# A change to a kernel

A Trainium2 kernel in raw Bass. Each change is traced through the code before it is run; then its result is given, and at the end why.

## The inputs

From the reference program:

~~~python
D_MODEL = 1024
BATCH = 1
SEQ = 512
DEPTH = 2
CTX_LEN = 256
GRID_W = 64
HEAD_DIM = 64
ROPE_PAIRS = HEAD_DIM // 4
ROPE_BASE = 10000.0
EPS = 1e-6
N_MOD = 6
NA_HEADS = 4
NA_WIN_ROWS = 8
NA_WIN_COLS = 16
NA_QBLK_W = 16
NA_KBAND_W = 32
DIFF_HEADS = 4
DIFF_QK_DIM = HEAD_DIM
DIFF_V_DIM = 2 * HEAD_DIM
DENSE_QBLOCK = 128
SWA_HEADS = 4
SWA_KV_HEADS = 2
SWA_GROUP = SWA_HEADS // SWA_KV_HEADS
SWA_WINDOW = 128
SWA_BLOCK = 128
N_BRANCH = 3
Q_NA = NA_HEADS * HEAD_DIM
Q_DIFF = DIFF_HEADS * 2 * DIFF_QK_DIM
Q_SWA = SWA_HEADS * HEAD_DIM
K_NA = NA_HEADS * HEAD_DIM
K_DIFF = DIFF_HEADS * 2 * DIFF_QK_DIM
K_SWA = SWA_KV_HEADS * HEAD_DIM
V_NA = NA_HEADS * HEAD_DIM
V_DIFF = DIFF_HEADS * DIFF_V_DIM
V_SWA = SWA_KV_HEADS * HEAD_DIM
O_NA = V_NA
O_DIFF = V_DIFF
O_SWA = SWA_HEADS * HEAD_DIM
Q_W = Q_NA + Q_DIFF + Q_SWA
K_W = K_NA + K_DIFF + K_SWA
KV_W = K_W + V_NA + V_DIFF + V_SWA
GATE_W = N_BRANCH * D_MODEL
IN_W = Q_W + KV_W + GATE_W
N_EXPERTS = 16
EC_CAPACITY = 2
def setup_inputs(seed: int = 0) -> dict:
    key = jax.random.key(seed)
    ks = jax.random.split(key, 22)
    D = D_MODEL
    def nrm(k, shape, s):
        return jax.random.normal(k, shape, jnp.float32) * s
    return {
        "x": nrm(ks[0], (BATCH, SEQ, D), 1.0),
        "c": nrm(ks[1], (BATCH, D), 1.0),
        "ctx": nrm(ks[2], (BATCH, CTX_LEN, D), 1.0),
        "c_ctx": nrm(ks[3], (D,), 1.0),
        "w_mod": nrm(ks[4], (DEPTH, D, N_MOD * D), 0.5 * D ** -0.5),
        "b_mod": nrm(ks[5], (DEPTH, N_MOD * D), 0.01),
        "norm1_g": 1.0 + nrm(ks[6], (DEPTH, D), 0.01),
        "w_in": nrm(ks[7], (DEPTH, D, IN_W), D ** -0.5),
        "na_rpb": nrm(ks[8], (DEPTH, NA_HEADS, 2 * NA_WIN_ROWS - 1, 2 * NA_WIN_COLS - 1), 0.1),
        "diff_lambda": nrm(ks[9], (DEPTH, 4, DIFF_QK_DIM), 0.1),
        "diff_subln_g": 1.0 + nrm(ks[10], (DEPTH, DIFF_V_DIM), 0.01),
        "swa_sink": nrm(ks[11], (DEPTH, SWA_HEADS), 0.5),
        "w_branch_na": nrm(ks[12], (DEPTH, O_NA, D), O_NA ** -0.5),
        "w_branch_diff": nrm(ks[13], (DEPTH, O_DIFF, D), O_DIFF ** -0.5),
        "w_branch_swa": nrm(ks[14], (DEPTH, O_SWA, D), O_SWA ** -0.5),
        "w_out": nrm(ks[15], (DEPTH, D, D), D ** -0.5),
        "norm2_g": 1.0 + nrm(ks[16], (DEPTH, D), 0.01),
        "w_router": nrm(ks[17], (DEPTH, D, N_EXPERTS), D ** -0.5),
        "w_expert_gate": nrm(ks[18], (DEPTH, N_EXPERTS, D, EXPERT_FF), D ** -0.5),
        "w_expert_up": nrm(ks[19], (DEPTH, N_EXPERTS, D, EXPERT_FF), D ** -0.5),
        "w_expert_down": nrm(ks[20], (DEPTH, N_EXPERTS, EXPERT_FF, D), EXPERT_FF ** -0.5),
        "final_g": 1.0 + nrm(ks[21], (D,), 0.01),
    }
def setup_inputs(seed=0):
    import zlib
    import numpy as np
    out = dict(_drawn_inputs(seed))
    spreads = {}
    factors = {'b_mod': 4.301,
     'norm1_g': 8.0,
     'na_rpb': 8.0,
     'diff_lambda': 6.9,
     'diff_subln_g': 8.0,
     'swa_sink': 8.0,
     'norm2_g': 7.622,
     'final_g': 5.479}
    for name, (base, spread) in spreads.items():
        noise = np.random.default_rng([zlib.crc32(name.encode()), seed]).standard_normal(out[name].shape)
        drawn = base * np.exp(spread * noise) if base else spread * noise
        out[name] = __import__('jax').numpy.asarray(drawn.astype(out[name].dtype))
    for name, factor in factors.items():
        out[name] = (out[name] * factor).astype(out[name].dtype)
    return out
~~~

## The kernel

This version passes the check below. Parts that the changes do not touch are left out, as marked.

~~~python
import math
from contextlib import ExitStack
import numpy as np
import concourse.bass as bass
from concourse import mybir
D = 1024
KD = D // 128
NC_, NL = 256, 512
NT = NC_ + NL
DEPTH = 2
# ... lines 11 to 16 stand in the diff
SCALE = 64 ** -0.5
EPS = 1e-6
FF_HALF = 512
MOD_SLOTS, QK_SLOTS, V_SLOTS, MERGE_SLOTS, OUT_SLOTS, MOE_SLOTS = 24, 8, 4, 16, 4, 12 * NE
QK0 = MOD_SLOTS
V0 = QK0 + QK_SLOTS
MERGE0 = V0 + V_SLOTS
OUT0 = MERGE0 + MERGE_SLOTS
MOE0 = OUT0 + OUT_SLOTS
LAYER_SLOTS = MOE0 + MOE_SLOTS
TOTAL_SLOTS = DEPTH * LAYER_SLOTS
O_BMOD, O_G1, O_G2, O_SUBG, O_LAM, O_SINK, O_WR = 0, 48, 56, 64, 192, 448, 452
# ... lines 29 to 34 stand in the diff
def unit_list():
    units = []
    for h in range(4):
        units.append(("na", h // 2, 8 + h // 2, 64 * h, 64 * h, h, None))
    for h in range(4):
        units.append(("diff", 2 + h, 10 + h, 256 + 128 * h, 256 + 128 * h, None, None))
    for j in range(2):
        for kv in range(2):
            head = 2 * kv + j
# ... lines 44 to 50 stand in the diff
    UNITS = unit_list()
    MAPS = [(u, half) for u in range(N_UNITS) for half in ((0, 1) if UNITS[u][0] == "diff" else (None,))]
    FIRST_MAP = [min(n for n, (v, _) in enumerate(MAPS) if v == u) for u in range(N_UNITS)]
# ... lines 54 to 72 stand in the diff
        mod = sb("mod", [128, 48, 2])
        amp = sb("amp", [128, 2, KD, 2])
# ... lines 75 to 82 stand in the diff
        sink8, ssq, rms4, rr4, zero_col = tiny[:, 68:72], tiny[:, 72:76], tiny[:, 76:80], tiny[:, 80:84], tiny[:, 84:85]
        def carve(at, *dims):
            n = int(np.prod(dims))
            assert at + n <= ARENA, (at, n)
            flat = arena[:, at:at + n]
            if len(dims) == 2:
                flat = flat.rearrange("p (a b) -> p a b", a=dims[0])
            return flat, at + n
# ... lines 91 to 95 left out
        o_tok, _ = carve(a_o, D)
        rope, a1 = carve(a_p, 2, NL)
        rot, a1 = carve(a1, NL)
        col_mask, _ = carve(a1, GRID_W)
        sq, a1 = carve(0, 2, NT)
        rstd, a1 = carve(a1, NT)
        xr, a1 = carve(a1, 2, NT)
        c_pad, a1 = carve(a1, KD, 32)
# ... lines 104 to 112 stand in the diff
        work_e, a1 = carve(a1, NT)
        pos_e, a1 = carve(a1, NT)
        mask_e, a1 = carve(a1, NT)
        zero_e, a1 = carve(a1, NT)
        best, a1 = carve(a1, 8)
        ex_t, a1 = carve(a1, 6, NE)
        red_t, a1 = carve(a1, 2, 6)
        aff_t, a1 = carve(a1, 6, NE)
        pos_t, a_s = carve(a1, 6, NE + 4)
        sel, a1 = carve(a_s, 4, 128)
        selw, a1 = carve(a1, 4, 128)
        selc, a1 = carve(a1, 2, 128)
        selcw, a1 = carve(a1, 2, 128)
        selw_t, a1 = carve(a1, NL)
        selcw_t, a1 = carve(a1, NC_)
        xs, a1 = carve(a1, KD, 128)
        xsc, a1 = carve(a1, KD, 128)
        silu, a1 = carve(0, 2, NT)
        hid, a1 = carve(a1, 2, NT)
        hid_t, a1 = carve(a1, 2, NT)
        y_pair, a1 = carve(a1, D)
        y_ctx, a1 = carve(a1, D)
        PS = [ctx.enter_context(nc.psum_tensor(f"PS{i}", [128, 1024], f32)) for i in range(4)]
        rpb_scr = [nc.dram_tensor(f"rpb_scr{L}", (60, 64, 128), f32, kind="Internal").ap() for L in range(DEPTH)]
        x_scr = nc.dram_tensor("x_scr", (128, KD, NT), f32, kind="Internal").ap()
        slot_loaded, slot_done = [sem(f"slot_loaded{s}") for s in range(RING)], sem("slot_done")
        consts_in, x_in_s, x_saved, out_done = sem("consts_in"), sem("x_in_s"), sem("x_saved"), sem("out_done")
        pad_zeroed = sem("pad_zeroed")
        small_in_s, rpb_in_s, rpb_out, bias_in, rope_in_s, x_back = (
            sems("small_in"), sems("rpb_in"), sems("rpb_out"), sems("bias_in"), sems("rope_in"), sems("x_back"))
        c_zeroed, c_ready, mod_ev, mod_tr, mod_done = (
            sems("c_zeroed"), sems("c_ready"), sems("mod_ev"), sems("mod_tr"), sems("mod_done"))
        NORMS = 2 * DEPTH + 1
        sq_done, sum_done, rms_done, xr_done, h_done = (
            sem("sq_done"), sem("sum_done"), sem("rms_done"), sem("xr_done"), sem("h_done"))
        consts_set = sem("consts_set")
        lam_in, lam_exp = sems("lam_in"), sems("lam_exp")
        qk_ev, rope_done, v_mm, v_ev, bias_done = (
            sems("qk_ev"), sems("rope_done"), sems("v_mm"), sems("v_ev"), sems("bias_done"))
        BLOCKS_BEFORE, n = {}, 0
        for L in range(DEPTH):
            for name, tokens in (("c", 0 if L == DEPTH - 1 else NC_), ("l", NL)):
                BLOCKS_BEFORE[L, name] = n
                n += tokens // 128
        q_staged, s_mm, max_done, exp_done, mix_done, pt_mm, pt_ev = (
            sem("q_staged"), sem("s_mm"), sem("max_done"), sem("exp_done"),
            sem("mix_done"), sem("pt_mm"), sem("pt_ev"))
# ... lines 160 to 167 stand in the diff
        ht_mm, ht_ev = sems("ht_mm"), sems("ht_ev")
        sel_done, selc_done, gat_mm, gat_ev, gatc_mm, gatc_ev, st_mm, st_ev = (
            sem("sel_done"), sem("selc_done"), sem("gat_mm"), sem("gat_ev"), sem("gatc_mm"),
            sem("gatc_ev"), sem("st_mm"), sem("st_ev"))
        selw_done, y_zeroed = sem("selw_done"), sems("y_zeroed")
        g_ev, hid_done, hidt_mm, hidt_ev, d_ev, dc_ev, cb_mm, cb_ev, cbc_mm, cbc_ev = (
            sem("g_ev"), sem("hid_done"), sem("hidt_mm"), sem("hidt_ev"), sem("d_ev"), sem("dc_ev"),
# ... lines 175 to 180 stand in the diff
            def done(self, ins):
                self.count += 1
                ins.then_inc(self.s, 1)
                self.engine.wait_ge(self.s, self.count + self.extra)
# ... lines 185 to 189 left out
        def finished(L, slots):
            return RING + L * LAYER_SLOTS + slots
        def pieces(last):
            return [(NC_, NT, 0)] if last else [(0, 512, 0), (512, NT, 512)]
        def segments(last):
            return [(0, NC_, NT, 0)] if last else [(1, 0, NC_, 0), (0, NC_, NT, NC_)]
# ... lines 196 to 199 left out
        block = ctx.enter_context(nc.Block())
        @block.sync
        def _(sp):
            rows = stream.rearrange("s p n -> p s n")
            def load(t, s, rotation):
                sp.wait_ge(slot_done, rotation * RING + s + 1)
                sp.dma_start(ring[:, s:s + 1, :], rows[:, bass.ds(t, 1), :]).then_inc(slot_loaded[s], 16)
            with sp.Fori(0, TOTAL_SLOTS // RING) as i:
                for s in range(RING):
# ... lines 209 to 212 left out
            sp.dma_start(out, h_fm[:, :, NC_:NT]).then_inc(out_done, 16)
            sp.wait_ge(out_done, 16)
        @block.gpsimd
        def _(pool):
            pool.dma_start(x_fm, x_in).then_inc(x_in_s, 16)
            pool.dma_start(glob[:, :], global_in).then_inc(consts_in, 16)
            for L in range(DEPTH):
                last = L == DEPTH - 1
                if L:
                    x_final(pool, L - 1)
                    pool.dma_start(x_scr, x_fm).then_inc(x_saved, 16)
# ... lines 224 to 233 left out
                for h in range(4):
                    for half in range(2):
                        first = (15 * h + 1 - half) * 64 * 128 + GRID_W - 1
                        shifted = bass.AP(rpb_scr[L].tensor, first, [[127, 64], [64 * 128, 14], [1, 64]])
                        dst = bias[64 * half:64 * half + 64, h, :].rearrange("p (r c) -> p r c", c=64)
                        pool.dma_start(dst, shifted).then_inc(bias_in[L], 16)
                def stage_queries(key, first, trips):
                    with pool.Fori(0, trips) as turn:
                        b = turn + BLOCKS_BEFORE[key]
                        for n, (u, _) in enumerate(MAPS):
# ... lines 244 to 246 left out
                                             qk[half:half + 64, UNITS[u][1], bass.ds(turn * 128 + first, 128)]
                                             ).then_inc(q_staged, 1)
                pool.wait_ge(qk_ev[L], N_Q + N_K)
                pool.wait_ge(rope_done[L], len(ROPE_BLOCKS))
# ... lines 251 to 260 stand in the diff
                n = L * LAYER_SLOTS + t
                pe.wait_ge(slot_loaded[n % RING], (rotations + n // RING + 1) * 16)
                return ring[:, n % RING, :]
            def norm_sums(n, last):
                for k in range(KD):
                    pe.wait_ge(sq_done, n * KD + k + 1)
                    for lo, hi, c in pieces(last):
# ... lines 268 to 278 stand in the diff
                    b = turn + BLOCKS_BEFORE[key]
                    def scores(n):
                        pe.wait_ge(q_staged, b * N_MAPS + n + 1)
                        pe.wait_ge(exp_done, b * N_MAPS + n + 1)
                        for lo in range(0, n_keys, 512):
                            hi = min(lo + 512, n_keys)
                            m = pe.matmul(PS[n % 2][:, lo:hi], q_pad[:, n % 2, :], qk[:, UNITS[MAPS[n][0]][2], lo:hi],
                                          start=True, stop=True)
                        m.then_inc(s_mm, 1)
                    def transposes(u):
# ... lines 289 to 293 left out
                        if u == 0:
                            pe.wait_ge(ot_ev, b + 1)
# ... lines 296 to 299 left out
                    def values(u):
                        kind, qb, kb_, vc, oc, br, sk = UNITS[u]
# ... lines 302 to 315 left out
                        if n - 3 in LAST_MAP:
                            values(LAST_MAP.index(n - 3))
                    pe.wait_ge(o_norm, b + 1)
                    for k in range(KD):
# ... lines 320 to 339 stand in the diff
                    for s in range(4):
                        w = take(L, t + s, 8 * turn) if p == 0 else ring[:, (L * LAYER_SLOTS + t + s) % RING, :]
                        for kk in range(2):
                            k = 2 * s + kk
                            row = w[:, 1024 * kk:1024 * kk + 1024]
                            n_t, width, src, at = ((2, 512, lhs, 0), (4, 256, lhs_c, 512))[p]
                            for g in range(n_t):
                                m = pe.matmul(PS[tile][128 // n_t * g:128 // n_t * (g + 1), at:at + width],
                                              src(k), row[:, width * g:width * (g + 1)],
                                              start=(k == 0), stop=(k == KD - 1))
# ... lines 350 to 355 stand in the diff
            pe.sem_inc(ot_mm, 1)
            pe.sem_inc(st_mm, 1)
            pe.wait_ge(consts_in, 16)
            pe.wait_ge(consts_set, 1)
            for L in range(DEPTH):
# ... lines 361 to 364 left out
                for r in range(3):
                    if r:
                        pe.wait_ge(mod_ev[L], r)
                    for k in range(KD):
                        w = take(L, KD * r + k)
# ... lines 370 to 372 left out
                        m.then_inc(slot_done, 1)
# ... lines 374 to 381 left out
                for s in range(QK_SLOTS):
                    if s >= 2:
                        pe.wait_ge(qk_ev[L], 2 * s - 2)
                    w = take(L, QK0 + s)
                    for j in (2 * s, 2 * s + 1):
                        if j < N_Q + N_K:
                            m = product(j % 4, w[:, 1024 * (j % 2):1024 * (j % 2) + 1024], h_fm, last and j < N_Q)
                    m.then_inc(slot_done, 1)
                wv = [take(L, V0 + s) for s in range(V_SLOTS)]
                pe.wait_ge(qk_ev[L], N_Q + N_K)
                for nb in range(NT // 128):
                    if nb >= 4:
                        pe.wait_ge(v_ev[L], nb - 3)
                    for k in range(KD):
                        for c in range(2):
                            m = pe.matmul(PS[nb % 4][:, 512 * c:512 * c + 448], h_fm[:, k, 128 * nb:128 * nb + 128],
# ... lines 398 to 401 left out
                    else:
                        m.then_inc(slot_done, V_SLOTS)
                pe.wait_ge(v_ev[L], NT // 128)
                pe.wait_ge(rope_done[L], len(ROPE_BLOCKS))
                if ctx_too:
                    heads((L, "c"), NC_ // 128, NC_)
# ... lines 408 to 424 stand in the diff
                pe.wait_ge(h_done, (2 * L + 2) * KD)
                for k in range(KD):
                    for lo, hi, c in pieces(last):
                        m = pe.matmul(PS[0][0:NE, c:c + hi - lo], small[:, O_WR + NE * k:O_WR + NE * k + NE],
                                      h2_fm[:, k, lo:hi], start=(k == 0), stop=(k == KD - 1))
# ... lines 430 to 452 left out
                def gather(p):
                    pe.wait_ge(sel_done, L * ROUNDS + p + 1)
                    for k in range(KD):
                        for nb in range(4):
                            m = pe.matmul(PS[2][:, 128 * k:128 * k + 128], h_tok[:, 2 + nb, 128 * k:128 * k + 128],
                                          sel[:, nb, :], start=(nb == 0), stop=(nb == 3))
                    m.then_inc(gat_mm, 1)
                def gather_context(p):
                    pe.wait_ge(selc_done, p + 1)
                    for k in range(KD):
                        for nb in range(2):
                            m = pe.matmul(PS[0][:, 128 * k:128 * k + 128], h_tok[:, nb, 128 * k:128 * k + 128],
# ... lines 465 to 474 left out
                def combine_context(p):
                    for c in range(4):
                        pe.wait_ge(cbc_ev, p * 4 + c + 1)
                        for k in (2 * c, 2 * c + 1):
                            at = 512 * (c % 2) + 256 * (k % 2)
                            m = pe.matmul(PS[3][:, at:at + 256], y_ctx[:, 128 * k:128 * k + 128], selcw_t,
# ... lines 481 to 486 stand in the diff
                    pe.wait_ge(gatc_ev, 1)
                pe.wait_ge(gat_ev, L * ROUNDS + 1)
                pe.wait_ge(y_zeroed[L], 1)
                with pe.Fori(0, NE // 4) as turn:
                    i = turn + L * (NE // 4)
                    for pair in range(2):
                        pr = i * 2 + pair
                        p = turn * 2 + pair
                        t = MOE0 + 24 * pair
# ... lines 496 to 563 left out
        def _(act):
            chain = Chain(act, act_chain)
            def norm(n, last, x_ready, gains, shifts, dst):
                x_ready()
                lo = NC_ if last else 0
                for k in range(KD):
                    if k >= 2:
                        act.wait_ge(sum_done, n * KD + k - 1)
                    act.activation(sq[:, k % 2, lo:NT], x_fm[:, k, lo:NT], ACT.Square).then_inc(sq_done, 1)
# ... lines 573 to 579 left out
                for k in range(KD):
                    act.wait_ge(xr_done, n * KD + k + 1)
                    for m_i, (v, a, b, c) in enumerate(segments(last)):
                        ins = act.activation(dst[:, k, a:b], xr[:, k % 2, a:b], ACT.Identity,
                                             bias=shifts(k, v), scale=gains(k, v))
                    ins.then_inc(h_done, 1)
            def modulation(L):
                for r in range(3):
                    act.wait_ge(slot_done, finished(L, KD * (r + 1)))
                    if r:
                        act.wait_ge(mod_tr[L], r)
                    act.activation(mod_row, PS[0][:, 0:512], ACT.Copy).then_inc(mod_ev[L], 1)
            def heads(key, first, trips, n_keys):
                L = key[0]
                latent = key[1] == "l"
                with act.Fori(0, trips) as turn:
                    b = turn + BLOCKS_BEFORE[key]
                    chain.enter(turn, 4)
                    def exps(n):
                        kind, qb, kb, vc, oc, br, sk = UNITS[MAPS[n][0]]
# ... lines 600 to 602 left out
                        if kind == "diff" or not latent:
                            before = MAPS[(n - 4) % N_MAPS][0] + 1 + (N_UNITS if n >= 4 else 0)
                            act.wait_ge(pt_mm, b * N_UNITS + before)
                            if sk is not None:
# ... lines 607 to 609 left out
                        else:
                            if sk is not None:
                                act.activation(tiny[:, t8 + 6:t8 + 7], sink8[:, sk:sk + 1], ACT.Exp, bias=nm, scale=SCALE)
                            act.activation(probs[:, n % 4, NC_:NT], probs[:, n % 4, NC_:NT], ACT.Exp, bias=nm,
                                           scale=SCALE, accum_out=tiny[:, t8 + 4:t8 + 5])
                            act.activation(probs[:, n % 4, 0:NC_], PS[n % 2][:, 0:NC_], ACT.Exp, bias=nm,
                                           scale=SCALE, accum_out=tiny[:, t8 + 5:t8 + 6]).then_inc(exp_done, 1)
                    def evacuate(u):
                        act.wait_ge(pt_mm, b * N_UNITS + u + 1 + N_UNITS)
                        act.wait_ge(o_mm, b * N_UNITS + u + 1)
                        act.activation(probs_t[:, u % 2, 0:n_keys], PS[2][:, 0:n_keys], ACT.Copy).then_inc(pt_ev, 1)
# ... lines 621 to 626 left out
                    for h in range(4):
                        chain.done(act.activation(junk[:, :], o_tok[:, 256 + 128 * h:384 + 128 * h], ACT.Square,
                                                  accum_out=ssq[:, h:h + 1]))
                    act.activation(rms4, ssq, ACT.Sqrt, bias=eps_col, scale=1.0 / 128).then_inc(sub_rms, 1)
                    act.wait_ge(ot_mm, b + 2)
# ... lines 632 to 645 stand in the diff
            act.sem_inc(d_ev, 1)
            act.wait_ge(consts_in, 16)
            act.wait_ge(consts_set, 1)
            for L in range(DEPTH):
# ... lines 650 to 660 left out
                norm(2 * L, False, x_ready_1, lambda k, v: amp[:, 0, k, v:v + 1], lambda k, v: mod[:, k, v:v + 1], h_fm)
# ... lines 662 to 664 left out
                for j in range(N_Q + N_K):
                    act.wait_ge(slot_done, finished(L, QK0 + j // 2 + 1))
                    lo = NC_ if last and j < N_Q else 0
                    act.activation(qk[:, j, lo:NT], PS[j % 4][:, 0:NT - lo], ACT.Copy).then_inc(qk_ev[L], 1)
                if L:
                    act.wait_ge(x_saved, 16)
# ... lines 671 to 681 stand in the diff
                     lambda k, v: mod[:, 24 + k, v:v + 1], h2_fm)
                lo = NC_ if last else 0
                act.wait_ge(lg_mm[L], 1)
                act.activation(logit_e[0:NE, lo:NT], PS[0][0:NE, 0:NT - lo], ACT.Copy).then_inc(lg_ev[L], 1)
                act.wait_ge(ex_in[L], 1)
                act.activation(ex_t[:, nb0:6, :], ex_t[:, nb0:6, :], ACT.Exp).then_inc(ex_out[L], 1)
                for n, nb in enumerate(range(nb0, 6)):
                    act.wait_ge(ht_mm[L], n + 1)
                    act.activation(h_tok[:, nb, :], PS[n % 2][:, :], ACT.Copy).then_inc(ht_ev[L], 1)
                wide = NT if ctx_too else NL
                def gathered(p):
                    act.wait_ge(gat_mm, L * ROUNDS + p + 1)
                    act.activation(xs.rearrange("p k s -> p (k s)"), PS[2][:, :], ACT.Copy).then_inc(gat_ev, 1)
                def gathered_context(p):
                    act.wait_ge(gatc_mm, p + 1)
                    act.activation(xsc.rearrange("p k s -> p (k s)"), PS[0][:, :], ACT.Copy).then_inc(gatc_ev, 1)
# ... lines 698 to 700 left out
                with act.Fori(0, NE // 4) as turn:
                    i = turn + L * (NE // 4)
                    for pair in range(2):
                        pr = i * 2 + pair
                        base = finished(L, MOE0 + 24 * pair)
                        for par in range(2):
                            act.wait_ge(slot_done, turn * 48 + base + 8 * par + 4)
# ... lines 708 to 711 left out
                        for par in range(2):
                            act.wait_ge(hidt_mm, pr * 2 + par + 1)
                            act.activation(hid_t[:, par, 0:wide], PS[3][:, 0:wide], ACT.Copy).then_inc(hidt_ev, 1)
                            act.wait_ge(slot_done, turn * 48 + base + 16 + 4 * par + 4)
                            for half in range(2):
                                ins = act.activation(y_pair[64 * par:64 * par + 64, 512 * half:512 * half + 512],
                                                     PS[0 if par else 2][64 * half:64 * half + 64, 0:512], ACT.Copy)
                            ins.then_inc(d_ev, 1)
# ... lines 720 to 723 left out
        def _(dve):
            chain = Chain(dve, dve_chain)
            done = chain.done
            def norm(n, last, x_ready):
                lo = NC_ if last else 0
# ... lines 729 to 738 left out
            def modulation(L):
                dve.wait_ge(small_in_s[L], 16)
                for r in range(3):
                    dve.wait_ge(mod_tr[L], r + 1)
                    cols = PS[1][:, 0:512].rearrange("p (c g v) -> p g c v", c=4, g=4)[:, :, :, 0:2]
                    dst = mod[:, 16 * r:16 * r + 16, :].rearrange("p (g c) v -> p g c v", g=4)
# ... lines 745 to 748 left out
                for n, off in ((0, O_G1), (1, O_G2)):
                    g = small[:, off:off + KD].unsqueeze(2).broadcast_to((128, KD, 2))
                    ins = dve.scalar_tensor_tensor(out=amp[:, n, :, :], in0=mod[:, 8 + 24 * n:16 + 24 * n, :],
# ... lines 752 to 754 left out
                ins.then_inc(mod_done[L], 1)
            def lambdas(L):
# ... lines 757 to 764 left out
                dve.tensor_scalar(g, g, 1.0 - init, None, ALU.mult).then_inc(lam_in[L], 1)
                dve.wait_ge(lam_exp[L], 1)
                dve.tensor_scalar(neg_lam, lam_b, lam_a, -init, ALU.subtract, ALU.add).then_inc(bias_done[L], 1)
            def heads(key, trips, n_keys):
# ... lines 769 to 773 left out
                with dve.Fori(0, trips) as turn:
                    b = turn + BLOCKS_BEFORE[key]
                    chain.enter(turn, steps + 1)
                    def maxima(n):
                        kind, qb, kb, vc, oc, br, sk = UNITS[MAPS[n][0]]
# ... lines 779 to 791 left out
                        if sk is not None:
                            done(dve.tensor_scalar(mx0, mx0, both, sink8[:, sk:sk + 1], ALU.max, ALU.max))
                            dve.tensor_scalar(nm, mx0, -SCALE, None, ALU.mult).then_inc(max_done, 1)
                        else:
                            dve.tensor_scalar(nm, mx0, both, -SCALE, ALU.max, ALU.mult).then_inc(max_done, 1)
# ... lines 797 to 808 left out
                    def outputs(u):
                        kind, qb, kb, vc, oc, br, sk = UNITS[u]
# ... lines 811 to 816 left out
                        if kind == "diff":
                            done(dve.reciprocal(rs, s0))
                        else:
                            if latent and sk is not None:
                                done(dve.tensor_scalar(s0, s0, s1, s2, ALU.add, ALU.add))
                            elif latent:
                                done(dve.tensor_scalar(s0, s0, s1, None, ALU.add))
                            elif sk is not None:
                                done(dve.tensor_scalar(s0, s0, s2, None, ALU.add))
                            done(dve.reciprocal(rs, s0))
                        dve.tensor_scalar(o_tok[:, oc:oc + w], PS[3][:, 512 * (u % 2):512 * (u % 2) + w], rs, None, ALU.mult
# ... lines 828 to 836 left out
                    done(dve.reciprocal(rr4, rms4))
                    dve.wait_ge(o_ev, b * N_UNITS + N_UNITS + 2)
                    for h in range(4):
                        o = o_tok[:, 256 + 128 * h:384 + 128 * h]
                        ins = dve.scalar_tensor_tensor(out=o, in0=o, scalar=rr4[:, h:h + 1],
                                                       in1=small[:, O_SUBG:O_SUBG + 128], op0=ALU.mult, op1=ALU.mult)
                    ins.then_inc(o_norm, 1)
                    if chain.count - chain.start != chain.step:
                        raise AssertionError((key, chain.count - chain.start, chain.step))
# ... lines 846 to 863 stand in the diff
            dve.sem_inc(dc_ev, 1)
            dve.memset(ones[:, :], 1.0)
            dve.memset(q_pad[:, :, :], 0.0)
            dve.memset(zero_col, 0.0)
            dve.memset(eps_col, EPS).then_inc(consts_set, 1)
            dve.wait_ge(consts_in, 16)
            for L in range(DEPTH):
# ... lines 871 to 873 left out
                lo = NC_ if last else 0
# ... lines 875 to 883 left out
                for n, j in enumerate(ROPE_BLOCKS):
# ... lines 885 to 887 left out
                    v = qk[:, j, NC_:NT]
                    done(dve.stream_shuffle(rot, v, [(c + 16) % 32 for c in range(32)]))
                    dve.tensor_tensor(v, v, rope[:, 0, :], ALU.mult)
                    done(dve.tensor_tensor(rot, rot, rope[:, 1, :], ALU.mult))
                    dve.tensor_tensor(v, v, rot, ALU.add).then_inc(rope_done[L], 1)
                for nb in range(NT // 128):
                    if nb < NT // 128 - 1:
                        dve.wait_ge(v_mm[L], nb + 1)
                    else:
                        dve.wait_ge(slot_done, finished(L, V0 + V_SLOTS))
# ... lines 898 to 901 left out
                done(dve.scalar_tensor_tensor(out=table, in0=table, scalar=1.0 / SCALE,
                                              in1=col_mask.unsqueeze(1).broadcast_to((128, 56, GRID_W)),
                                              op0=ALU.mult, op1=ALU.add))
                if ctx_too:
                    heads((L, "c"), NC_ // 128, NC_)
# ... lines 907 to 922 stand in the diff
                                                       op0=ALU.mult, op1=ALU.add)
                    ins.then_inc(out_ev[L], 1)
                dve.wait_ge(out_ev[L], KD)
                norm(2 * L + 1, last, lambda: None)
# ... lines 927 to 929 left out
                done(dve.tensor_reduce(red_t[:, 0, nb0:6], logits, AX, ALU.max))
                dve.tensor_tensor(ex_t[:, nb0:6, :], logits, red_t[:, 0, nb0:6].unsqueeze(2).broadcast_to((128, nb_n, NE)),
                                  ALU.subtract).then_inc(ex_in[L], 1)
                dve.wait_ge(ex_out[L], 1)
                done(dve.tensor_reduce(red_t[:, 1, nb0:6], ex_t[:, nb0:6, :], AX, ALU.add))
                done(dve.reciprocal(red_t[:, 0, nb0:6], red_t[:, 1, nb0:6]))
                dve.tensor_tensor(aff_t[:, nb0:6, :], ex_t[:, nb0:6, :],
                                  red_t[:, 0, nb0:6].unsqueeze(2).broadcast_to((128, nb_n, NE)), ALU.mult
                                  ).then_inc(aff_done[L], 1)
                done(dve.memset(zero_e[0:NE, :], 0.0))
                dve.wait_ge(at_mm[L], 1)
                dve.tensor_copy(aff_e[0:NE, lo:NT], PS[2][0:NE, lo:NT])
                done(dve.tensor_copy(work_e[0:NE, lo:NT], PS[2][0:NE, lo:NT]))
                for v, a, b, c in segments(last):
                    work = work_e[0:NE, a:b]
                    for _ in range((CAP_C if v else CAP_L) // 8):
                        done(dve.max(best[0:NE, :], work))
                        done(dve.match_replace(work, best[0:NE, :], work, -1.0))
                done(dve.tensor_tensor(mask_e[0:NE, lo:NT], work_e[0:NE, lo:NT], aff_e[0:NE, lo:NT], ALU.not_equal))
# ... lines 949 to 959 left out
                def pick(dst, pos, tokens, first, n_experts, cap):
                    shape = (128, tokens[1] - tokens[0], n_experts, cap)
                    at = pos[:, tokens[0]:tokens[1], bass.ds(first, n_experts)].unsqueeze(3).broadcast_to(shape)
                    slot = iota[:, 0:cap].unsqueeze(1).unsqueeze(1).broadcast_to(shape)
                    return dve.tensor_tensor(dst.rearrange("p n (e s) -> p n e s", s=cap), at, slot, ALU.is_equal)
                def weigh(dst, tokens, first, n_experts, cap):
                    shape = (128, tokens[1] - tokens[0], n_experts, cap)
# ... lines 967 to 977 left out
                def combined_context(p):
                    for c in range(4):
                        dve.wait_ge(cbc_mm, p * 4 + c + 1)
                        for k in (2 * c, 2 * c + 1):
                            at = 512 * (c % 2) + 256 * (k % 2)
                            ins = dve.scalar_tensor_tensor(out=x_fm[:, k, 0:NC_], in0=PS[3][:, at:at + 256],
                                                           scalar=mod[:, 40 + k, 1:2], in1=x_fm[:, k, 0:NC_],
                                                           op0=ALU.mult, op1=ALU.add)
                        ins.then_inc(cbc_ev, 1)
# ... lines 987 to 993 left out
                with dve.Fori(0, NE // 4) as turn:
                    i = turn + L * (NE // 4)
                    chain.enter(turn, 3 if ctx_too else 2)
                    for pair in range(2):
# ... lines 998 to 1011 left out
                        for par in range(2):
                            dve.wait_ge(g_ev, pr * 2 + par + 1)
                            dve.wait_ge(slot_done, turn * 48 + base + 8 * par + 8)
# ... lines 1015 to 1024 left out
                        if ctx_too:
                            for par in range(2):
                                q = 2 * pair + par
                                dve.wait_ge(slot_done, turn * 48 + base + 16 + 4 * par + 4)
                                for g in range(4):
                                    ins = dve.tensor_copy(y_ctx[32 * q:32 * q + 32, 256 * g:256 * g + 256],
                                                          PS[0 if par else 2][32 * g:32 * g + 32, 512:768])
                                ins.then_inc(dc_ev, 1)
# ... lines 1033 to 1055 left out
def layer_stream(l, a):
# ... lines 1057 to 1074 left out
    gate, up, down = (a[n][l].reshape(NE, 4, 2, 128, D).transpose(0, 1, 3, 2, 4).reshape(NE, 4, 128, SLOT)
# ... lines 1076 to 1082 left out
def kernel(**inputs):
# ... lines 1084 to 1090 left out
    x_fm = tokens.T.reshape(KD, 128, NT).transpose(1, 0, 2)
# ... lines 1092 to 1111 left out
~~~

## The check

Each version is built for the chip and then run in the instruction-level simulator with its race detector on. The run must end, and the outputs must be finite and agree with the reference within bounds. A version can fail by a data race, a semaphore race, a deadlock, NaN or inf, wrong values, a read of memory that it has not written, or a refusal by the build. The simulator fills memory that was never written with NaN and refuses most reads of bytes that still belong to an earlier tile. The race detector takes semaphore waits and drains, with what follows from them, as order. Queue order serves between TensorE's matmuls and transposes, except in the row-tile case below; on another engine it does not order a compute instruction's write after an earlier compute instruction's read, whatever the distance. It also counts as data races, when nothing orders them, two engines on one PSUM bank and 32-partition quadrant, reads included; two matmuls from different row tiles of one tiling mode into one bank and quadrant; and two Pool instructions in which different Q7 cores both read or both write the same 16 partitions, the cores being counted from each operand's start partition. A wait on an engine's compute instruction covers its earlier compute instructions. Most reads of SBUF or PSUM bytes last written under another tensor's name are refused, padding included.

## Change 1, to the kernel above

~~~diff
--- before.py
+++ after.py
@@ -11,6 +11,7 @@
 GRID_W = 64
 NE = 16
 CAP_L, CAP_C = 2 * NL // NE, 2 * NC_ // NE
+W_BUFS = 3
 SLOT = 2048
 RING = 6
 NEG = -1.0e30
@@ -29,6 +30,8 @@
 SMALL = O_WR + 128
 O_C, O_FG, O_ID, O_IOTA = 0, 16, 24, 152
 GLOBAL = O_IOTA + 64
+ARENA = 27030
+REGIONS = (("region_x", KD * NT), ("region_h", KD * NT), ("arena", ARENA))
 N_Q, N_K = 8, 7
 ROPE_BLOCKS = (2, 3, 4, 5, 6, 7, 10, 11, 12, 13, 14)
 N_UNITS, N_MAPS = 12, 16
@@ -44,7 +47,7 @@
             units.append(("swa", 6 + j, 14, 768 + 64 * kv, 768 + 64 * head, 4, head))
     return units
 def build(nc, stream, x_in, small_in, global_in, rope_in, mask_in, rpb_in, out):
-    f32 = mybir.dt.float32
+    f32, f32r = mybir.dt.float32, mybir.dt.float32r
     ALU = mybir.AluOpType
     ACT = mybir.ActivationFunctionType
     AX = mybir.AxisListType.X
@@ -54,19 +57,13 @@
     LAST_MAP = [max(n for n, (v, _) in enumerate(MAPS) if v == u) for u in range(N_UNITS)]
     ctx = ExitStack()
     with ctx:
-        def sb(name, shape):
-            return ctx.enter_context(nc.sbuf_tensor(name, shape, f32))
+        def sb(name, shape, dtype=f32, stack=ctx):
+            return stack.enter_context(nc.sbuf_tensor(name, shape, dtype))
         def sem(name):
             return ctx.enter_context(nc.semaphore(name))
         def sems(name):
             return [sem(f"{name}{L}") for L in range(DEPTH)]
         ring = sb("ring", [128, RING, SLOT])
-        region_x = sb("region_x", [128, KD * NT])
-        region_h = sb("region_h", [128, KD * NT])
-        x_fm = region_x[:, :].rearrange("p (k t) -> p k t", k=KD)
-        o_fm = x_fm
-        h_fm = region_h[:, :].rearrange("p (k t) -> p k t", k=KD)
-        h_tok = region_h[:, :].rearrange("p (n d) -> p n d", n=NT // 128)
         small = sb("small", [128, SMALL])
         glob = sb("glob", [128, GLOBAL])
         ones = sb("ones", [128, 128])
@@ -75,8 +72,18 @@
         tiny = sb("tiny", [128, 96])
         junk = sb("junk", [128, 128])
         q_pad = sb("q_pad", [128, 2, 128])
-        ARENA = 27030
-        arena = sb("arena", [128, ARENA])
+        with ExitStack() as place:
+            region_x, region_h, arena = (sb(n, [128, w], f32, place) for n, w in REGIONS)
+        region_x_r, region_h_r = (sb(n + "_r", [128, w], f32r) for n, w in REGIONS[:2])
+        merge_out = sb("merge_out", [128, KD + 3, NT])
+        h_hi_r = sb("h_hi_r", [128, KD, NT], f32r)
+        o_hi_r = sb("o_hi_r", [128, KD, NT], f32r)
+        w_hi_r = sb("w_hi_r", [128, W_BUFS, 1024], f32r)
+        w_lo_r = sb("w_lo_r", [128, W_BUFS, 1024], f32r)
+        x_fm = region_x[:, :].rearrange("p (k t) -> p k t", k=KD)
+        o_fm = x_fm
+        h_fm = region_h[:, :].rearrange("p (k t) -> p k t", k=KD)
+        h_tok = region_h[:, :].rearrange("p (n d) -> p n d", n=NT // 128)
         ident = glob[:, O_ID:O_ID + 128]
         iota = glob[:, O_IOTA:O_IOTA + 64]
         eps_col, neg_lam, lam_a, lam_b = (tiny[:, c:c + 1] for c in (64, 65, 66, 67))
@@ -104,9 +111,10 @@
         mod_row, a1 = carve(a1, 512)
         rpb_pad = arena[0:60, a1:a1 + 128]
         lam_t, _ = carve(a1 + 128, 64)
-        y_fm, a1 = carve(0, KD, NT)
-        gate, a1 = carve(a1, 3, NT)
-        term, _ = carve(a1, 3, NT)
+        y_fm = merge_out[:, 0:KD, :]
+        gate = merge_out[:, KD:KD + 3, :]
+        h_hi, o_hi, w_hi = (r[:, :, :].bitcast(f32) for r in (h_hi_r, o_hi_r, w_hi_r))
+        h_lo_r, o_lo_r = (r[:, :].rearrange("p (k t) -> p k t", k=KD) for r in (region_h_r, region_x_r))
         h2_fm, a_e = carve(KD * NT, KD, NT)
         logit_e, a1 = carve(a_e, NT)
         aff_e, a1 = carve(a1, NT)
@@ -160,8 +168,9 @@
         o_mm, o_ev, sub_rms, o_norm, ot_mm, ot_ev = (
             sem("o_mm"), sem("o_ev"), sem("sub_rms"), sem("o_norm"),
             sem("ot_mm"), sem("ot_ev"))
-        gate_mm, gate_ev, br_mm, br_ev, y_done, out_ev = (
-            sems("gate_mm"), sems("gate_ev"), sems("br_mm"), sems("br_ev"), sems("y_done"), sems("out_ev"))
+        gate_ev, br_ev, y_done, out_ev = sems("gate_ev"), sems("br_ev"), sems("y_done"), sems("out_ev")
+        prod_mm, w_hi_done, w_lo_done, hi_done, lo_done = (
+            sem("prod_mm"), sem("w_hi_done"), sem("w_lo_done"), sem("hi_done"), sem("lo_done"))
         lg_mm, lg_ev, lt_mm, ex_in, ex_out, aff_done, at_mm, pos_done, pos_tr, router_done = (
             sems("lg_mm"), sems("lg_ev"), sems("lt_mm"), sems("ex_in"), sems("ex_out"), sems("aff_done"),
             sems("at_mm"), sems("pos_done"), sems("pos_tr"), sems("router_done"))
@@ -175,6 +184,10 @@
             sem("cb_mm"), sem("cb_ev"), sem("cbc_mm"), sem("cbc_ev"))
         dve_chain, act_chain = sem("dve_chain"), sem("act_chain")
         ROUNDS, ROUNDS_C = NE // 2 + 1, NE // 4 + 1
+        def products(L, n):
+            return 6 + 7 * KD * L + n
+        def units(L, n):
+            return products(L, 6 * (n // 4) + n % 4 if n <= 4 * KD else 2 * KD + n)
         class Chain:
             def __init__(self, engine, s):
                 self.engine, self.s, self.count, self.extra = engine, s, 0, 0
@@ -251,10 +264,26 @@
                 if not last:
                     stage_queries((L, "c"), 0, NC_ // 128)
                 stage_queries((L, "l"), NC_, NL // 128)
+                def lower_weights(n, i=0):
+                    pool.wait_ge(w_hi_done, 5 * KD * L + n + 1 + i * 12)
+                    slot = (L * LAYER_SLOTS + MERGE0 + n // 2) % RING
+                    ins = pool.tensor_tensor(w_lo_r[:, n % W_BUFS, :], ring[:, slot, 1024 * (n % 2):1024 * (n % 2) + 1024],
+                                             w_hi[:, n % W_BUFS, :], ALU.subtract)
+                    ins.then_inc(w_lo_done, 1)
+                    if n % 2:
+                        pool.wait_ge(w_lo_done, 5 * KD * L + n + 1 + i * 12)
+                        pool.sem_inc(slot_done, 1)
+                with pool.Fori(0, 2) as i:
+                    for n in range(12):
+                        lower_weights(n, i)
+                for n in range(24, 34):
+                    lower_weights(n)
                 pool.wait_ge(y_done[L], KD + 1)
                 if L:
                     pool.wait_ge(x_saved, 16)
                 pool.dma_start(x_fm, x_scr if L else x_in).then_inc(x_back[L], 16)
+                for n in range(34, 5 * KD):
+                    lower_weights(n)
         @block.tensor
         def _(pe):
             def take(L, t, rotations=0):
@@ -268,11 +297,11 @@
                         m = pe.matmul(PS[2][:, c:c + hi - lo], ones[:, :], sq[:, k % 2, lo:hi],
                                       start=(k == 0), stop=(k == KD - 1))
                     m.then_inc(sum_done, 1)
-            def product(tile, weights, moving, last, kn=KD, start=True):
-                for k in range(kn):
+            def product(tile, weights, moving, last):
+                for k in range(KD):
                     for lo, hi, c in pieces(last):
                         m = pe.matmul(PS[tile][:, c:c + hi - lo], weights[:, 128 * k:128 * k + 128],
-                                      moving[:, k, lo:hi], start=(k == 0), stop=(k == kn - 1))
+                                      moving[:, k, lo:hi], start=(k == 0), stop=(k == KD - 1))
                 return m
             def heads(key, trips, n_keys):
                 with pe.Fori(0, trips) as turn:
@@ -320,20 +349,30 @@
                         m = pe.transpose(PS[2][:, 128 * k:128 * k + 128], o_tok[:, 128 * k:128 * k + 128], ident)
                     m.then_inc(ot_mm, 1)
                 pe.wait_ge(ot_ev, BLOCKS_BEFORE[key] + trips + 1)
-            def merge_block(L, j, t, rotations):
+            def split_product(tile, n, hi, lo_, last, k0=0, kn=KD, arriving=None):
+                b = n % W_BUFS
+                for k in range(k0, k0 + kn):
+                    if arriving is not None:
+                        pe.wait_ge(lo_done, arriving + k + 1)
+                    for lo, hi_t, c in pieces(last):
+                        for w, v in ((w_hi_r, hi), (w_hi_r, lo_), (w_lo_r, hi)):
+                            m = pe.matmul(PS[tile][:, c:c + hi_t - lo], w[:, b, 128 * k:128 * k + 128], v[:, k, lo:hi_t],
+                                          start=(k == k0 and w is w_hi_r and v is hi),
+                                          stop=(k == k0 + kn - 1 and w is w_lo_r))
+                m.then_inc(prod_mm, 1)
+            def merge_block(L, j, i=0):
                 last = L == DEPTH - 1
-                wa = take(L, t, rotations)
-                pe.wait_ge(br_ev[L], 3 * j + 1)
-                product(0, wa[:, 0:1024], h_fm, last).then_inc(gate_mm[L], 1)
-                pe.wait_ge(br_ev[L], 3 * j + 2)
-                product(1, wa[:, 1024:2048], h_fm, last).then_inc(slot_done, 1)
-                wb = take(L, t + 1, rotations)
-                pe.wait_ge(br_ev[L], 3 * j + 3)
-                product(2, wb[:, 0:1024], h_fm, last).then_inc(gate_mm[L], 1)
+                block = 3 * i + j
+                for br in range(3):
+                    pe.wait_ge(w_lo_done, 5 * KD * L + 4 * block + br + 1)
+                    pe.wait_ge(br_ev[L], 3 * block + br + 1)
+                    split_product(br, 4 * j + br, h_hi_r, h_lo_r, last,
+                                  arriving=3 * KD * L if j == 0 and br == 0 else None)
+                pe.wait_ge(w_lo_done, 5 * KD * L + 4 * block + 4)
                 for br, (k0, kn) in enumerate(((0, 2), (2, 4), (6, 2))):
-                    pe.wait_ge(gate_ev[L], 3 * j + br + 1)
-                    m = product(br, wb[:, 1024 + 128 * k0:2048], o_fm[:, k0:KD, :], last, kn)
-                    m.then_inc(slot_done if br == 2 else br_mm[L], 1)
+                    pe.wait_ge(gate_ev[L], 3 * block + br + 1)
+                    split_product(br, 4 * j + 3, o_hi_r, o_lo_r, last, k0, kn,
+                                  arriving=(3 * L + 1) * KD if j == 0 else None)
             def expert_up(L, turn, t, tile, lhs, lhs_c, ctx_too):
                 passes = (0, 1) if ctx_too else (0,)
                 for p in passes:
@@ -350,6 +389,7 @@
                         if p == passes[-1]:
                             m.then_inc(slot_done, 1)
             pe.sem_inc(slot_done, RING)
+            pe.sem_inc(prod_mm, 6)
             pe.sem_inc(s_mm, 2)
             pe.sem_inc(pt_mm, N_UNITS)
             pe.sem_inc(o_mm, 2)
@@ -408,17 +448,17 @@
                 heads((L, "l"), NL // 128, NT)
                 with pe.Fori(0, 2) as i:
                     for j in range(3):
-                        merge_block(L, 3 * i + j, MERGE0 + 2 * j, i)
+                        merge_block(L, j, i)
                 for j in (6, 7):
-                    merge_block(L, j, MERGE0 + 2 * j, 0)
-                pe.wait_ge(y_done[L], KD + 1)
-                for s in range(OUT_SLOTS):
-                    if s >= 2:
-                        pe.wait_ge(out_ev[L], 2 * s - 2)
-                    w = take(L, OUT0 + s)
-                    for j in (2 * s, 2 * s + 1):
-                        m = product(j % 4, w[:, 1024 * (j % 2):1024 * (j % 2) + 1024], y_fm, last)
-                    m.then_inc(slot_done, 1)
+                    merge_block(L, j)
+                for j in range(KD):
+                    pe.wait_ge(w_lo_done, 5 * KD * L + 4 * KD + j + 1)
+                    if j < 3:
+                        pe.wait_ge(br_ev[L], 3 * KD + j + 1)
+                    elif j >= 4:
+                        pe.wait_ge(out_ev[L], j - 3)
+                    split_product(j % 4, 4 * KD + j, h_hi_r, h_lo_r, last,
+                                  arriving=(3 * L + 2) * KD if j == 0 else None)
                 pe.wait_ge(out_ev[L], KD)
                 norm_sums(2 * L + 1, last)
                 nb0 = 2 if last else 0
@@ -481,6 +521,7 @@
                                           start=True, stop=True)
                         m.then_inc(cbc_mm, 1)
                     pe.wait_ge(cbc_ev, p * 4 + 4 + 2)
+                take(L, MOE0 + RING - 1)
                 gather(0)
                 if ctx_too:
                     gather_context(0)
@@ -632,14 +673,24 @@
                     act.activation(o_fm[:, :, bass.ds(turn * 128 + first, 128)],
                                    PS[2][:, :].rearrange("p (k t) -> p k t", k=KD), ACT.Copy).then_inc(ot_ev, 1)
                 chain.leave(trips)
-            def merge_block(L, j, done):
+            def upper_weights(L, n, i=0):
+                slot = L * LAYER_SLOTS + MERGE0 + n // 2
+                if n % 2 == 0:
+                    act.wait_ge(slot_loaded[slot % RING], (i + slot // RING + 1) * 16)
+                act.wait_ge(prod_mm, units(L, n + 1 - W_BUFS) + i * 18)
+                act.activation(w_hi_r[:, n % W_BUFS, :], ring[:, slot % RING, 1024 * (n % 2):1024 * (n % 2) + 1024],
+                               ACT.Copy).then_inc(w_hi_done, 1)
+            def upper(dst, src, k, lo):
+                act.activation(dst[:, k, lo:NT], src[:, k, lo:NT], ACT.Copy).then_inc(hi_done, 1)
+            def merge_block(L, j, i=0):
                 lo = NC_ if L == DEPTH - 1 else 0
-                for br in range(3):
-                    if br == 1:
-                        act.wait_ge(slot_done, done)
-                    else:
-                        act.wait_ge(gate_mm[L], 2 * j + 1 + br // 2)
-                    act.activation(gate[:, br, lo:NT], PS[br][:, 0:NT - lo], ACT.Sigmoid).then_inc(gate_ev[L], 1)
+                for u in range(4):
+                    upper_weights(L, 4 * j + u + 2, i)
+                    if u == 0:
+                        act.wait_ge(y_done[L], 3 * i + j + 1)
+                    if u < 3:
+                        act.wait_ge(prod_mm, products(L, 6 * j + u + 1) + i * 18)
+                        act.activation(gate[:, u, lo:NT], PS[u][:, 0:NT - lo], ACT.Sigmoid).then_inc(gate_ev[L], 1)
             act.sem_inc(exp_done, 2)
             act.sem_inc(pt_ev, 1)
             act.sem_inc(ot_ev, 1)
@@ -671,11 +722,27 @@
                 if ctx_too:
                     heads((L, "c"), 0, NC_ // 128, NC_)
                 heads((L, "l"), NC_, NL // 128, NT)
+                lo = NC_ if last else 0
+                full = L * LAYER_SLOTS + MERGE0 + RING - 1
+                act.wait_ge(slot_loaded[full % RING], (full // RING + 1) * 16)
+                upper_weights(L, 0)
+                act.wait_ge(ot_ev, BLOCKS_BEFORE[L, "l"] + NL // 128 + 1)
+                for k in range(KD):
+                    upper(h_hi_r, h_fm, k, lo)
+                upper_weights(L, 1)
+                for k in range(KD):
+                    upper(o_hi_r, o_fm, k, lo)
                 with act.Fori(0, 2) as i:
                     for j in range(3):
-                        merge_block(L, 3 * i + j, finished(L, MERGE0 + 2 * j + 1) + i * 6)
+                        merge_block(L, j, i)
                 for j in (6, 7):
-                    merge_block(L, j, finished(L, MERGE0 + 2 * j + 1))
+                    merge_block(L, j)
+                act.wait_ge(prod_mm, products(L, 6 * KD - 3))
+                for k in range(KD):
+                    act.wait_ge(y_done[L], k + 2)
+                    upper(h_hi_r, y_fm, k, lo)
+                for n in range(4 * KD + 2, 5 * KD):
+                    upper_weights(L, n)
                 def x_ready_2():
                     act.wait_ge(out_ev[L], KD)
                 norm(2 * L + 1, last, x_ready_2, lambda k, v: amp[:, 1, k, v:v + 1],
@@ -846,18 +913,18 @@
                 chain.leave(trips)
             def merge_block(L, j, finish):
                 lo = NC_ if L == DEPTH - 1 else 0
-                dve.wait_ge(y_done[L], j + 1)
                 for br in range(3):
-                    if br == 2:
-                        dve.wait_ge(slot_done, finish)
-                    else:
-                        dve.wait_ge(br_mm[L], 2 * j + 1 + br)
-                    dve.tensor_tensor(term[:, br, lo:NT], gate[:, br, lo:NT], PS[br][:, 0:NT - lo], ALU.mult
+                    dve.wait_ge(prod_mm, finish + br)
+                    dve.tensor_tensor(gate[:, br, lo:NT], gate[:, br, lo:NT], PS[br][:, 0:NT - lo], ALU.mult
                                       ).then_inc(br_ev[L], 1)
                 dve.wait_ge(br_ev[L], 3 * j + 6)
-                done(dve.tensor_tensor(term[:, 0, lo:NT], term[:, 0, lo:NT], term[:, 1, lo:NT], ALU.add))
+                done(dve.tensor_tensor(gate[:, 0, lo:NT], gate[:, 0, lo:NT], gate[:, 1, lo:NT], ALU.add))
                 dst = y_fm[:, bass.ds(j, 1), lo:NT]
-                dve.tensor_tensor(dst, term[:, 0:1, lo:NT], term[:, 2:3, lo:NT], ALU.add).then_inc(y_done[L], 1)
+                dve.tensor_tensor(dst, gate[:, 0:1, lo:NT], gate[:, 2:3, lo:NT], ALU.add).then_inc(y_done[L], 1)
+            def lower(n, dst, src, rounded, k, lo):
+                dve.wait_ge(hi_done, n * KD + k + 1)
+                dve.tensor_tensor(dst[:, k, lo:NT], src[:, k, lo:NT], rounded[:, k, lo:NT], ALU.subtract
+                                  ).then_inc(lo_done, 1)
             dve.sem_inc(o_ev, 2)
             dve.sem_inc(cb_ev, 4)
             dve.sem_inc(cbc_ev, 2)
@@ -907,16 +974,22 @@
                 heads((L, "l"), NL // 128, NT)
                 dve.sem_inc(br_ev[L], 3)
                 dve.sem_inc(y_done[L], 1)
+                for k in range(KD):
+                    lower(3 * L, h_lo_r, h_fm, h_hi, k, lo)
+                for k in range(KD):
+                    lower(3 * L + 1, o_lo_r, o_fm, o_hi, k, lo)
                 with dve.Fori(0, 2) as i:
                     chain.enter(i, 3)
                     for j in range(3):
-                        merge_block(L, 3 * i + j, finished(L, MERGE0 + 2 * j + 2) + i * 6)
+                        merge_block(L, 3 * i + j, products(L, 6 * j + 4) + i * 18)
                 chain.leave(2)
                 for j in (6, 7):
-                    merge_block(L, j, finished(L, MERGE0 + 2 * j + 2))
+                    merge_block(L, j, products(L, 6 * j + 4))
+                for k in range(KD):
+                    lower(3 * L + 2, h_lo_r, y_fm, h_hi, k, lo)
                 dve.wait_ge(x_back[L], 16)
                 for j in range(KD):
-                    dve.wait_ge(slot_done, finished(L, OUT0 + j // 2 + 1))
+                    dve.wait_ge(prod_mm, products(L, 6 * KD + j + 1))
                     for v, a, b, c in segments(last):
                         ins = dve.scalar_tensor_tensor(out=x_fm[:, j, a:b], in0=PS[j % 4][:, c:c + b - a],
                                                        scalar=mod[:, 16 + j, v:v + 1], in1=x_fm[:, j, a:b],
~~~

### Trace

1. Hunks in order.
- `W_BUFS = 3`; `ARENA` and `REGIONS` become globals; `f32r` is added; `sb` takes a dtype and a stack.
- `region_x`, `region_h`, `arena` are allocated and released. `region_x_r`, `region_h_r`, `merge_out`, `h_hi_r`, `o_hi_r`, `w_hi_r`, `w_lo_r` take their place. `y_fm` and `gate` move to `merge_out`; `term` goes.
- `gate_mm`, `br_mm` go; `prod_mm`, `w_hi_done`, `w_lo_done`, `hi_done`, `lo_done` come, with `products` and `units`.
- Pool: `lower_weights`, which also increments `slot_done`.
- PE: `split_product`, new merge and out loops, `sem_inc(prod_mm, 6)`, `take(L, MOE0 + RING - 1)`.
- ACT: `upper_weights`, `upper`, new `merge_block`.
- DVE: in-place `gate`, `lower`, waits on `prod_mm`.

2. Space. The released bytes are 24576 + 24576 + 108120. The two `_r` regions have equal widths and so cover the old ones. Above the arena's start: `merge_out` 11·768·4 = 33792, `h_hi_r` and `o_hi_r` 24576 each, `w_hi_r` and `w_lo_r` 12288 each. The sum is 107520, below 108120. No peak rises.

3. Does a read meet bytes written under another name? `lower` reads `h_fm` (region_h) and writes `h_lo_r` (region_h_r) at one k; PE reads it under region_h_r. Later `h_tok` is written as region_h before `gather`. For region_x, `o_lo_r` is read by PE, then the DMA rewrites all of `x_fm` as region_x before the out step reads it. The `w_hi`, `h_hi`, `o_hi` views are bitcasts of the same tensors. In the last layer `upper` and `lower` write 256..767, the columns of `pieces(True)`. The arena's `sq`, `xr`, `h2_fm` and MoE carvings are produced afresh after the merge; the fills of `pos_t` padding and `y_ctx` stand in omitted lines.

4. Operand legality. Both matmul operands are f32r, produced as f32r by ACT, DVE or Pool, and each bitcast read is of 4-byte data. Pool touches only SBUF, as the Trainium skill's PSUM page requires. Each piece is at most 512 columns: 0..511 and 512..767 fall in separate banks; the last layer has one piece.

5. Counting products. One layer has 8·6 + 8 = 56 = 7·KD, matching `products`. `units(0,4)` = 6+6 = 12; `units(0,7)` = 6+9 = 15; `units(0,33)` = 6+49 = 55. `units(0,-2)` = 6-6+2 = 2, met by the initial 6 (n=0). Unit n writes buffer n%3 after n-2 units, so unit n-3 is finished. Trip 1 adds 12 units (12%3 = 0), 18 products and 6 slots (one rotation), so the fixed indices remain right.

6. Do ACT and PE deadlock? Block 0: units 0 and 1 are prepared ahead. u=0 prepares unit 2 after 0 products, then waits product 1, which needs `w_lo_done` 1. u=1 prepares unit 3 after product 1. u=2 prepares unit 4 after product 2, then the third gate is made. u=3 prepares unit 5 after product 3. Branch products need unit 3, present, and the three gates, present. Block 1 then waits 6 products, reachable. Block 7 ends with unit 33. Pool runs to 33 before waiting for `y_done` 9, while blocks need only units up to 31. After that ACT makes 34 after 48 products and 35 after 49; PE's out j=0 uses unit 32. No cycle.

7. PSUM reuse. PE waits `br_ev` 3·block+br+1: block 0 is met by the initial 3, block 1 needs 4, the first multiply. A branch product waits for `gate_ev` of its tile. Out j=0..2 waits 25..27; the eight blocks bring 3+24 = 27. Tile 3 was last evacuated by DVE in heads, ordered by `o_norm`. Out j=4 waits `out_ev` 1. DVE waits `products(48+j+1)`. No two engines meet in a bank.

8. `gate` in place. DVE waits `products(6j+4+br)`; PE issued that product after `gate_ev`, so the sigmoid has landed. `br_ev` 3j+6 covers all three multiplies before the add, `done` covers the add, and ACT rewrites gate only after `y_done` 3i+j+1, block 0 using the initial 1. Three `done` calls per trip match `chain.enter(i, 3)`.

9. Can the wide `w_hi_r` buffer overwrite attention data still in use? `upper_weights(L, 0)` precedes the `ot_ev` wait. ACT has already waited `ot_mm` b+2 of the last block, after PE's `o_norm` wait; PE's score, value and transpose reads, the DVE outputs and the Pool staging all lie before it. ACT's own Squares are covered by `chain.done`. The in-place exps are covered through `exp_done`. Reading the last `o_fm` copy is guarded by `ot_ev` at 1 + all blocks. This closes.

10. Splits. `hi_done` and `lo_done` grow by 24 per layer; targets 3L·8, (3L+1)·8, (3L+2)·8 plus k+1 agree. PE's first gate waits each `lo_done` of h; the branches of j=0 wait o's with k0..k0+kn-1. The overwrite of `h_hi_r` with y waits `products(45)`, block 7's third gate product; remaining branches read only o. `y_done` k+2 covers y block k. DVE overwrites `h_lo_r` only after that `hi_done`, so its PE readers are done. The DMA over region_x follows `y_done` 9, after all branch products.

11. Ring and `slot_done`: can Pool and PE increments be confused? ACT waits slot 41 loaded; that load required `slot_done` 42, all V increments. Pool begins afterwards. It adds 20, one per odd n, after both halves are read (`w_lo_done` implies `w_hi_done`). PE's next increments are in MoE, after `take` of slot 61, whose load needed `slot_done` 62 = 6+56, Pool's last. The value waited is (61//6+1)·16 = 176, correct. Both handovers are ordered, and slots 42 onwards load as 36 onwards are released.

12. Norm 2 writes `sq`, `xr` and `h2_fm` over `merge_out`, `h_hi_r` and `o_hi_r`. ACT and DVE both wait `out_ev` KD, after every out product; ACT's read of `y_fm` reaches it through `hi_done`, `lo_done`, `prod_mm`. The start flag is set only on the first hi·hi product of each piece; the dropped lo·lo term is tiny.

13. Weighing: no printed line leads to a fault. The riskiest access is the write of `w_hi_r` over arena bytes used by attention, closed by `act.wait_ge(ot_mm, b + 2)`; next is the shared `slot_done`, closed by `take(L, MOE0 + RING - 1)` and the `full` wait. Residual risk lies in omitted arena fills and the f32r rules of the builder. The forecast is a pass.

Verdict before the run: it passes the check (chance of passing: 82 in 100).

### Result

The version passed the check.

## Why change 1 passed

A near version read memory that it had not written, or went out of bounds:

~~~text
RuntimeError: Attempt to read data for sbuf tensor arena (id: 17) accessed memory that's potentially conflicting with
  - h_hi_r (line 61, 
~~~

From that version to this one:

~~~diff
--- before.py
+++ after.py
@@ -114,7 +114,5 @@
         y_fm = merge_out[:, 0:KD, :]
         gate = merge_out[:, KD:KD + 3, :]
-        h_hi, a1 = carve((KD + 3) * NT, KD, NT)
-        o_hi, a1 = carve(a1, KD, NT)
-        w_hi, a1 = carve(a1, W_BUFS, 1024)
+        h_hi, o_hi, w_hi = (r[:, :, :].bitcast(f32) for r in (h_hi_r, o_hi_r, w_hi_r))
         h_lo_r, o_lo_r = (r[:, :].rearrange("p (k t) -> p k t", k=KD) for r in (region_h_r, region_x_r))
         h2_fm, a_e = carve(KD * NT, KD, NT)
@@ -524,4 +522,5 @@
                         m.then_inc(cbc_mm, 1)
                     pe.wait_ge(cbc_ev, p * 4 + 4 + 2)
+                take(L, MOE0 + RING - 1)
                 gather(0)
                 if ctx_too:
@@ -725,4 +724,6 @@
                 heads((L, "l"), NC_, NL // 128, NT)
                 lo = NC_ if last else 0
+                full = L * LAYER_SLOTS + MERGE0 + RING - 1
+                act.wait_ge(slot_loaded[full % RING], (full // RING + 1) * 16)
                 upper_weights(L, 0)
                 act.wait_ge(ot_ev, BLOCKS_BEFORE[L, "l"] + NL // 128 + 1)
~~~

The rule comes from the stated check and the message: most reads under `arena` of bytes last written under another tensor's name are refused. ACT writes the rounded part through `h_hi_r`, `o_hi_r` and `w_hi_r`; DVE's `lower` and Pool's `lower_weights` read it back as f32.

In the near version those reads went through `h_hi, a1 = carve((KD + 3) * NT, KD, NT)` and its two neighbours, views of `arena`. Column 8448 is where `h_hi_r` starts, after the 11·768 columns of `merge_out`, so the bytes were the same and only the name differed. The message reports a read of `arena` conflicting with `h_hi_r`; it is cut off and names no instruction. The reader is likely DVE's `src - rounded` for `h_hi`.

Here `h_hi, o_hi, w_hi = (r[:, :, :].bitcast(f32) for r in (h_hi_r, o_hi_r, w_hi_r))` keeps the written tensor's name and changes only the dtype. The orders `hi_done` and `w_hi_done` are unchanged.

The near version also lacked `take(L, MOE0 + RING - 1)` and the `full` wait. Both order the handover of `slot_done` between PE and Pool increments. Its message says nothing about them; what would happen with only those missing is not run.

On a chip. No chip run of this version is shown, and a pass in the simulator leaves that open.

The trace in hindsight. The forecast was right. Step 3 decided it: it asked for the writer's name and found that the f32 views "are bitcasts of the same tensors". Step 11 closed the shared `slot_done` with correct counts (42, 20, 62, 176). Step 12 has one false claim: norm 2 writes "over `merge_out`, `h_hi_r` and `o_hi_r`". `h2_fm` ends at column 12288, while `o_hi_r` starts at 14592, so norm 2 does not reach it; the ordering by `out_ev` stands. Step 3 left the arena fills to omitted lines. The pass settles its doubts about those fills and the builder's f32r rules, for the build and simulator only.

To carry over. When tensors are laid over the bytes of a released one and written at another dtype, check that each read back goes through the tensor that was written or a bitcast of it, not through a slice of the old one.
